# A change to a kernel

A Trainium2 kernel in raw Bass. Each change is traced through the code before it is run; then its result is given, and at the end why.

## The inputs

From the reference program:

~~~python
D_MODEL = 1024
BATCH = 1
SEQ = 128
DEPTH = 2
DEC_BATCH = 1
DEC_SEQ = 256
PAST_LEN = 128
GRID_W = 64
N_MIXERS = 2
N_A_LAYERS = (DEPTH + 1) // 2
N_B_LAYERS = DEPTH // 2
A_HEAD_DIM = 64
A_HEADS = D_MODEL // A_HEAD_DIM
A_KV_HEADS = 4
B_HEAD_DIM = 64
B_HEADS = D_MODEL // (2 * B_HEAD_DIM)
N_EXPERTS = 16
N_GROUPS = 4
EXPERTS_PER_GROUP = N_EXPERTS // N_GROUPS
TOP_K = 2
D_EXPERT = 512
N_MOD = 6
ROPE_THETA = 10000.0
Q_BLOCK = 128
EPS = 1e-6
kernel_name = 'hybrid_diffusion_gqa_diffattn_grouped_moe_step'
_drawn_inputs = setup_inputs
def setup_inputs(seed: int = 0) -> dict:
    key = jax.random.key(seed)
    ks = jax.random.split(key, 32)
    f32 = jnp.float32
    nrm = lambda k, shape, s: jax.random.normal(k, shape, f32) * s
    D = D_MODEL
    return {
        'x_prompt': nrm(ks[0], (BATCH, SEQ, D), 1.0),
        'x_sample': nrm(ks[1], (DEC_BATCH, DEC_SEQ, D), 1.0),
        'cache_k_a': nrm(ks[2], (DEC_BATCH, N_A_LAYERS, PAST_LEN, A_KV_HEADS, A_HEAD_DIM), 1.0),
        'cache_v_a': nrm(ks[3], (DEC_BATCH, N_A_LAYERS, PAST_LEN, A_KV_HEADS, A_HEAD_DIM), 1.0),
        'cache_k_b': nrm(ks[4], (DEC_BATCH, N_B_LAYERS, PAST_LEN, B_HEADS, 2, B_HEAD_DIM), 1.0),
        'cache_v_b': nrm(ks[5], (DEC_BATCH, N_B_LAYERS, PAST_LEN, B_HEADS, 2 * B_HEAD_DIM), 1.0),
        'c': nrm(ks[6], (DEC_BATCH, D), 1.0),
        'c_ctx': nrm(ks[7], (D,), 1.0),
        'w_mod': nrm(ks[8], (DEPTH, D, N_MOD * D), 0.5 * D ** -0.5),
        'b_mod': nrm(ks[9], (DEPTH, N_MOD * D), 0.02),
        'g_attn': 1.0 + nrm(ks[10], (DEPTH, D), 0.02),
        'g_ffn': 1.0 + nrm(ks[11], (DEPTH, D), 0.02),
        'w_qkv_a': nrm(ks[12], (N_A_LAYERS, D, (A_HEADS + 2 * A_KV_HEADS) * A_HEAD_DIM), D ** -0.5),
        'w_o_a': nrm(ks[13], (N_A_LAYERS, A_HEADS * A_HEAD_DIM, D), (A_HEADS * A_HEAD_DIM) ** -0.5),
        'g_q_a': 1.0 + nrm(ks[14], (N_A_LAYERS, A_HEAD_DIM), 0.02),
        'g_k_a': 1.0 + nrm(ks[15], (N_A_LAYERS, A_HEAD_DIM), 0.02),
        'w_qkv_b': nrm(ks[16], (N_B_LAYERS, D, 3 * D), D ** -0.5),
        'w_o_b': nrm(ks[17], (N_B_LAYERS, D, D), D ** -0.5),
        'lam_q1': nrm(ks[18], (N_B_LAYERS, B_HEAD_DIM), 0.1),
        'lam_k1': nrm(ks[19], (N_B_LAYERS, B_HEAD_DIM), 0.1),
        'lam_q2': nrm(ks[20], (N_B_LAYERS, B_HEAD_DIM), 0.1),
        'lam_k2': nrm(ks[21], (N_B_LAYERS, B_HEAD_DIM), 0.1),
        'g_sub_b': 1.0 + nrm(ks[22], (N_B_LAYERS, 2 * B_HEAD_DIM), 0.02),
        'w_router': nrm(ks[23], (D, N_EXPERTS), D ** -0.5),
        'b_router': nrm(ks[24], (N_EXPERTS,), 0.01),
        'w_gate': nrm(ks[25], (DEPTH, N_EXPERTS, D, D_EXPERT), D ** -0.5),
        'w_up': nrm(ks[26], (DEPTH, N_EXPERTS, D, D_EXPERT), D ** -0.5),
        'w_down': nrm(ks[27], (DEPTH, N_EXPERTS, D_EXPERT, D), D_EXPERT ** -0.5),
        'g_final': 1.0 + nrm(ks[28], (D,), 0.02),
    }
def setup_inputs(seed=0):
    import zlib
    import numpy as np
    out = dict(_drawn_inputs(seed))
    spreads = {}
    factors = {'g_attn': 2.943,
     'g_q_a': 8.0,
     'g_k_a': 3.014,
     'lam_q2': 2.893,
     'lam_k2': 2.685,
     'g_sub_b': 25.651,
     'g_final': 7.495,
     'cache_k_a': 8.0,
     'cache_v_a': 8.0,
     'cache_k_b': 8.0,
     'cache_v_b': 8.0}
    for name, (base, spread) in spreads.items():
        noise = np.random.default_rng([zlib.crc32(name.encode()), seed]).standard_normal(out[name].shape)
        drawn = base * np.exp(spread * noise) if base else spread * noise
        out[name] = __import__('jax').numpy.asarray(drawn.astype(out[name].dtype))
    for name, factor in factors.items():
        out[name] = (out[name] * factor).astype(out[name].dtype)
    return out
~~~

## The kernel

This version passes the check below. Parts that the changes do not touch are left out, as marked.

~~~python
from contextlib import ExitStack
import numpy as np
import concourse.bass as bass
from concourse import mybir
F32 = mybir.dt.float32
I32 = mybir.dt.int32
ALU = mybir.AluOpType
ACT = mybir.ActivationFunctionType
X = mybir.AxisListType.X
P = 128
D = 1024
NT = 3
KC = D // P
E = 16
NG = 4
GRID_W = 64
CAP = 64
# ... lines 18 to 20 left out
SLOT = 4096
NSLOT = 6
DEEP = 3
N_MOD = 6
C_ID, C_UP, C_ONE = 0, 128, 256
C_COS, C_SIN = 384, 512
C_REVE, C_REVG, C_THR, C_IOTA = 640, 656, 660, 665
C_TOK = C_IOTA + CAP
# ... lines 29 to 37 left out
C_N = C_BR + E
# ... lines 39 to 67 left out
        col = (tok % GRID_W).astype(np.float32)[:, None] * inv
# ... lines 69 to 79 left out
def hybrid_step_kernel(nc, t_):
    with ExitStack() as ctx:
        def sb(name, shape, dt=F32):
            return ctx.enter_context(nc.sbuf_tensor(name, shape, dt))
        sems = {}
        def S(name):
            if name not in sems:
                sems[name] = ctx.enter_context(nc.semaphore(name))
            return sems[name]
        FIRST = dict(mod_ps=12, cols_turned=1, mod_sb=12, mod_stored=32, ld_gate_attn=32, ld_cache=32, xn_ready=3,
                     xn_turned=6, mod_bias=32, hT_dve=3, hT_act=3, qkv_done=9, qkv_copied=9, qk_ready=3, qk_turned=10, qkT_dve=5,
                     qkT_act=5, state_out=32, s_done=24, nm_ready=24, p_ready=24, p_turned=24, pT_act=24, pT_dve=24,
# ... lines 92 to 99 stand in the diff
        FIRST |= dict(one_hot_main=E // 2, x_picked_main=E // 2 - 1, xT_main=E // 2 - 1, gu_half=E, down_half=E,
                      pick_one=2, row_one=2, turned_one=2, xT_one=2)
        def tile_sem(name, l):
            return S(f"{name}{l}") if name.endswith("_more") else S(name)
        def at(name, l, n):
            if name.endswith("_more"):
                return tile_sem(name, l), n
            return S(name), n + (FIRST[name] if l == 1 else 0)
        mod_d = nc.dram_tensor("mod_scratch", [2, 2, N_MOD * D], F32, kind="Internal").ap()
# ... lines 109 to 113 left out
        cf = sb("cf", [P, C_N])
        modsb = sb("modsb", [P, 12, P])
        cs = sb("cs", [P, KC, 32])
        cvec = sb("cvec", [P, 2, KC])
        colp = sb("colp", [P, 2, 2, KC])
        a1 = sb("a1", [P, 2, KC])
        rope_qk = sb("rope_qk", [P, 2, 2, 2, 64])
        small = sb("small", [P, 16])
        ss = sb("ss", [P, 64])
        rs = sb("rs", [P, 64])
# ... lines 124 to 130 stand in the diff
        eidi = sb("eidi", [P, E], I32)
        rkm = sb("rkm", [P, E * NT])
        rkq = sb("rkq", [P, E * NT])
        rkx = sb("rkx", [P, NT])
        PS = ctx.enter_context(nc.psum_tensor("PS", [P, 8, 512], F32))
        gcol = cf[:, C_G:C_B].rearrange("p (l k) -> p l k", l=2)
        bcol = cf[:, C_B:C_QK].rearrange("p (l m k) -> p l m k", l=2, m=2)
# ... lines 138 to 141 left out
        ident = cf[:, C_ID:C_ID + P]
# ... lines 143 to 148 left out
        hT = r1.rearrange("p (k n) -> p k n", k=KC)
        qT = r1.rearrange("p (k n) -> p k n", k=KC)
        xn = r2.rearrange("p (t n) -> p t n", t=NT)
        q = xn
        k_ = r3.rearrange("p (t n) -> p t n", t=NT)
# ... lines 154 to 160 left out
        zero = gate_flat[:, 1536:2048]
# ... lines 162 to 171 left out
        W_E, W_S = 3072, 3072 + 3 * SLOT
# ... lines 173 to 177 left out
        ys = work[:, W_S + 1024:W_S + 2560].rearrange("p (b n) -> p b n", b=3)
        hotp = work[:, W_S + 2560:W_S + 2944].rearrange("p (t n) -> p t n", t=NT)
        hot1 = modsb[:, 4:7, :]
        hotx = work[:, W_S + 2944:W_S + 3136].rearrange("p (t n) -> p t n", t=NT)
        wE = [ring[:, 0:3, :], ring[:, 3:6, :], work[:, W_E:W_S].rearrange("p (m n) -> p m n", m=3)]
        yk = [ring[:, 4 + k, 0:3072].rearrange("p (t n) -> p t n", t=NT) for k in range(2)]
# ... lines 184 to 189 stand in the diff
        rt = work[:, W_S + 3136:W_S + 4096]
# ... lines 191 to 194 left out
        ahead, takes = (work[:, W_S + 256 * i:W_S + 256 * (i + 1)].rearrange("p (a b) -> p a b", a=E) for i in range(2))
# ... lines 196 to 215 left out
        for kind, l, j, s in jobs:
# ... lines 217 to 223 left out
        for (kind, l, j), s in zip(jobs_b, (3, 0, 1, 2, 4, 5, 3, 0, 1, 2, 4, 5, 3, 4, 0, 1)):
# ... lines 225 to 235 left out
        def _(sp):
# ... lines 237 to 244 left out
            def part(l, i, m, half, before, e=None):
                w = (t_["w_gate"], t_["w_up"], t_["w_down"])[m]
                src = w[l, i:i + 1] if e is None else w[l, bass.ds(e, 1)]
                sp.wait_ge(*before)
                slot = 3 * (i % DEEP) + m
                to, sem = wE[i % DEEP][:, m, 2048 * half:2048 * (half + 1)], (w_second if half else w_ready)[slot]
                if m < 2:
                    src = src.rearrange("a (p k) n -> (a p) k n", k=KC)[:, 4 * half:4 * half + 4, :]
                    sp.dma_start(to.rearrange("p (k n) -> p k n", k=4), src).then_inc(sem, 16)
                else:
                    src = src.rearrange("a (q p) n -> p (a q) n", p=P)[:, 2 * half:2 * half + 2, :]
                    sp.dma_start(to.rearrange("p (q n) -> p q n", q=2), src).then_inc(sem, 16)
            PARTS = ((0, 0), (1, 0), (0, 1), (1, 1), (2, 0), (2, 1))
            def experts(l):
# ... lines 259 to 268 left out
                sp.wait_ge(*at("order_ready", l, 1))
# ... lines 270 to 274 left out
                for s in range(NSLOT):
                    last = max(range(s // 3, E, DEEP))
                    freed[s] = at("gu_main" if s % 3 < 2 else "down_main", l, last + 1)
            sp.dma_start(cvec[:].rearrange("p v k -> p (v k)"), t_["cond"]).then_inc(S("ld_c"), 16)
            for n, (kind, l, j, _s) in enumerate(jobs):
                load(kind, l, j)
                if n == 3:
                    sp.dma_start(lamv.rearrange("p a b -> p (a b)"), t_["lam"]).then_inc(S("ld_lam"), 16)
                if n == 0:
                    sp.dma_start(x[:, 0, :], t_["x_prompt"][0]).then_inc(S("ld_x"), 16)
                    sp.dma_start(x[:, 1:3, :], t_["x_sample"][0].rearrange("(t p) n -> p t n", p=P)).then_inc(S("ld_x"), 16)
# ... lines 286 to 293 stand in the diff
        def _(pool):
# ... lines 295 to 301 stand in the diff
                pool.wait_ge(S("mod_bias"), 64)
                pool.wait_ge(*at("mod_sb", l, 12))
                for vec in range(2):
                    pool.dma_start(mod_d[l, vec].rearrange("(n g c) -> g n c", g=4, c=P)[:, 4:12, :],
                                   modsb[vec:P:32, 4:12, :], accum_op=ALU.add).then_inc(S("mod_stored"), 16)
            def row_bc(dst, l, vec, m, sem):
                pool.dma_start(dst, bc(mod_d[l, vec, m * D:(m + 1) * D])).then_inc(S(sem), 16)
# ... lines 309 to 314 left out
            def states(l):
                n = 256 if l == 0 else 1024
                pool.wait_ge(*at("qkv_copied", l, 9 if l == 0 else 18))
                pool.dma_start(t_[f"state_v{l}"], v[:, 0, 0:n]).then_inc(S("state_out"), 16)
                if l == 0:
                    pool.wait_ge(*at("qk_ready", 0, 1))
                pool.dma_start(t_[f"state_k{l}"], k_[:, 0, 0:n]).then_inc(S("state_out"), 16)
            def ffn_rows(l):
# ... lines 323 to 325 left out
                pool.dma_start(gbc, bc(t_["g_ffn"][l])).then_inc(S("ld_rows"), 16)
# ... lines 327 to 342 left out
            def moe_dmas(l):
                pool.wait_ge(*at("h_stored", l, 48))
                for pair in range(1, E // 2):
# ... lines 346 to 354 stand in the diff
                for par in range(2):
                    pool.wait_ge(*at(f"y_stored{par}", l, 16 * (E - 2)))
                pool.wait_ge(*at("more_stored", l, 1))
                for t in range(NT):
                    for k in range(2):
                        pool.indirect_dma_start(yk[k][:, t, :], None, y_d,
                                                bass.IndirectOffsetOnAxis(ap=rti[:, NT * k + t:NT * k + t + 1], axis=0)
                                                ).then_inc(S(f"ld_y{t}"), 16)
            pool.wait_ge(S("lam_dots"), 1)
# ... lines 364 to 370 stand in the diff
            pool.wait_ge(S("y_cleared"), 16)
# ... lines 372 to 378 stand in the diff
            pool.wait_ge(*at("mod_stored", 1, 32))
# ... lines 380 to 387 stand in the diff
        steps = [(t, pr) for t in range(NT) for pr in range(8)]
# ... lines 389 to 399 left out
        QK_BANK = (1, 3, 5, 6)
# ... lines 401 to 411 left out
        def _(pe):
# ... lines 413 to 416 left out
            def mod_slot(l, j):
# ... lines 418 to 422 left out
                for k in range(KC):
                    for g in range(4):
                        mm = pe.matmul(PS[32 * g:32 * g + 32, 7, 0:P], cs[:, k, :],
                                       ring[:, s, 512 * k + P * g:512 * k + P * (g + 1)], start=(k == 0), stop=(k == KC - 1))
                mm.then_inc(S("mod_ps"), 1)
            def turn_cols(l, bank):
                pe.wait_ge(*at("mod_sb", l, 4))
                for j in range(4):
                    tr = pe.transpose(PS[:, bank, P * j:P * (j + 1)], modsb[:, j, :], ident)
                tr.then_inc(S("cols_turned"), 1)
            def norm_transposes(l, t):
                pe.wait_ge(*at("xn_ready", l, t + 1))
                for half in range(2):
                    g = 2 * t + half
# ... lines 437 to 443 stand in the diff
                        n = NT * j + t
                        if j == 0:
                            ready(t)
# ... lines 447 to 452 stand in the diff
                        if then and j == nslots - 1 and t:
# ... lines 454 to 467 stand in the diff
                    elif b < 3 and what == "q" and l == 0:
# ... lines 469 to 473 left out
                    for c in range(cnt):
                        i = a + c
                        if what == "k":
                            src = kc[:, P * i:P * (i + 1)] if b == 3 else k_[:, b, P * i:P * (i + 1)]
                        else:
                            src = q[:, b, P * i:P * (i + 1)]
                        tr = pe.transpose(PS[:, QK_BANK[n % 4], P * c:P * (c + 1)], src, ident)
                    tr.then_inc(S("qk_turned"), 1)
            def scores(l, i):
# ... lines 483 to 494 left out
                mm.then_inc(S("s_done"), 1)
# ... lines 496 to 568 left out
            def experts(l):
                base = moe_base[l]
                second = [l * len(range(s // 3, E, DEEP)) for s in range(3 * DEEP)]
                def tag(b):
                    return "more" if b else "main"
# ... lines 574 to 603 left out
                def pick_further(e, nth):
# ... lines 605 to 609 left out
                    mm.then_inc(tile_sem("x_picked_more", l), 1)
                    pe.wait_ge(*at("x_row_more", l, nth))
# ... lines 612 to 620 left out
                def gate_up(b, e, nth, between=None):
                    if b:
                        pe.wait_ge(*at("xT_more", l, nth))
# ... lines 624 to 626 left out
                    for k in range(KC):
# ... lines 628 to 632 left out
                        for g in range(2):
                            mm = pe.matmul(PS[64 * g:64 * g + 64, 4 * b + 1, :],
# ... lines 635 to 637 left out
                        if k == 3 and not b:
                            mm.then_inc(S("gu_half"), 1)
                    mm.then_inc(tile_sem(f"gu_{tag(b)}", l), 1)
                def turn_w():
                    pe.wait_ge(*at("hot_scaled", l, 1))
                    for i in range(2):
                        for t in range(NT):
                            for g in range(2):
                                mm = pe.matmul(PS[CAP * g:CAP * (g + 1), 4 + i, P * t:P * (t + 1)],
                                               hotp[:, t, CAP * i:CAP * (i + 1)], ident, start=True, stop=True)
# ... lines 648 to 660 stand in the diff
                        tr = pe.transpose(PS[:, 4 if b else bank, P * c:P * (c + 1)], hE[:, b, P * c:P * (c + 1)], ident)
                    tr.then_inc(tile_sem(f"h_turned_{tag(b)}", l), 1)
                def down(b, e, nth, bank=3):
                    if l == 0 and e == 0 and not b:
# ... lines 665 to 671 stand in the diff
                            weights(2, 1, e)
                        for g in range(2):
                            mm = pe.matmul(PS[64 * g:64 * g + 64, 4 * b + bank, :],
                                           hTt[:, b, f % 2, 64 * (f // 2):64 * (f // 2) + 64],
                                           w[:, 1024 * f + 512 * g:1024 * f + 512 * (g + 1)], start=(f == 0), stop=(f == 3))
                        if f == 1 and not b:
                            mm.then_inc(S("down_half"), 1)
                    mm.then_inc(tile_sem(f"down_{tag(b)}", l), 1)
# ... lines 680 to 684 left out
                for e in range(E):
                    if e < E - 2:
                        nx = pe.value_load(nxi[0:1, e:e + 1], min_val=0, max_val=5)
                        with pe.If(nx > 0):
                            with pe.Fori(0, nx):
                                pe.reg_add(more, more, 1)
                                nth = pe.snap(more)
                                pick_further(e, nth)
                                gate_up(1, e, nth)
                                turn_h(1, nth)
                                down(1, e, nth)
                            pe.nop()
                        with pe.Else():
# ... lines 698 to 703 stand in the diff
                        if l == 0:
# ... lines 705 to 715 left out
                    if e == 0:
# ... lines 717 to 723 stand in the diff
                    mod_slot(0, 1)
                    pe.wait_ge(S("ld_par"), 16)
                    for t in range(NT):
                        norm_transposes(0, t)
# ... lines 728 to 734 stand in the diff
                qk_transposes(l)
                attention(l)
                o_transposes(l)
                project(l, "wo", 2, oT, oT_ready(l), lambda t, l=l: logits(l, t))
# ... lines 739 to 749 left out
        def _(dve):
            chain = [0]
            def link(ins):
                chain[0] += 1
                ins.then_inc(S("dve_chain"), 1)
                dve.wait_ge(S("dve_chain"), chain[0])
            def done(ins, sem, n):
                sem = S(sem) if isinstance(sem, str) else sem
                ins.then_inc(sem, 1)
                dve.wait_ge(sem, n)
            roots = [0]
            def rstd(n, inv_n, o=0):
                roots[0] += 1
# ... lines 763 to 772 stand in the diff
                    dve.wait_ge(S("hT_act"), NT)
                turned = PS[:, bank, :].rearrange("p (m j g v c) -> p m j g v c", m=2, j=2, g=4, c=1)
                for vec in range(2):
                    ins = dve.tensor_tensor(colp[:, vec, :, :].rearrange("p m (j g) -> p m j g", j=2),
                                            turned[:, :, :, :, vec, 0],
                                            bcol[:, l, :, :].rearrange("p m (j g) -> p m j g", j=2), ALU.add)
# ... lines 779 to 786 stand in the diff
                for c in range(4):
                    ins = dve.tensor_scalar(hT[:, c, P * t:P * (t + 1)], PS[:, 2 * t, P * c:P * (c + 1)],
                                            a1[:, vec, c:c + 1], colp[:, vec, 0, c:c + 1], ALU.mult, ALU.add)
                ins.then_inc(S("hT_dve"), 1)
            def rope_tables():
                link(dve.tensor_scalar(gqk[:, 0, :], gqk[:, 0, :], 0.125, None, ALU.mult))
                for w in range(2):
                    for t in range(2):
# ... lines 795 to 799 left out
                        for f in range(2):
                            ins = dve.tensor_tensor(o4[:, :, f, :], s4[:, :, f, :], g4[:, :, 1 - f, :], ALU.mult)
# ... lines 802 to 890 left out
            def sub_norm(t):
                dve.wait_ge(S("o_squared"), 8 * (t + 1))
                rstd(8, 1.0 / P, 8 * t)
                for h in range(8):
                    ins = dve.scalar_tensor_tensor(q[:, t, P * h:P * (h + 1)], q[:, t, P * h:P * (h + 1)],
                                                   rs[:, 8 * t + h:8 * t + h + 1], gsub, ALU.mult, ALU.mult)
                done(ins, "o_ready", t + 1)
            def attention(l):
                n = len(steps)
                for i in range(n + 3):
# ... lines 901 to 908 left out
                    if l == 1 and i in SUB_AT:
                        sub_norm(SUB_AT.index(i))
            def oT_even(l):
                dve.wait_ge(*at("state_out", l, 32))
                for g in range(0, 6, 2):
                    dve.wait_ge(*at("o_turned", l, g + 1))
                    dve.tensor_copy(oT[:, 0:4, P * (g // 2):P * (g // 2 + 1)],
# ... lines 916 to 921 stand in the diff
                        for vec in range(2):
                            ins = dve.scalar_tensor_tensor(sbc[:, vec, 1, :], sbc[:, vec, 1, :], 1.0, gbc, ALU.add, ALU.mult)
                        link(ins)
# ... lines 925 to 933 left out
            def norm_ffn(l, t):
                dve.wait_ge(*at("sq_ffn", l, t + 1))
                rstd(1, 1.0 / D, t)
                vec = min(t, 1)
# ... lines 938 to 1078 left out
            def experts(l):
                more = dve.alloc_register(f"dve_more{l}")
                dve.reg_mov(more, 0)
                def tag(b):
                    return "more" if b else "main"
# ... lines 1084 to 1098 left out
                    dve.tensor_tensor(h4, h4, wq.unsqueeze(3).to_broadcast([P, NT, 2, CAP]), ALU.mult).then_inc(S("hot_scaled"), 1)
# ... lines 1100 to 1127 left out
                def further(e):
                    nx = dve.value_load(nxi[0:1, e:e + 1], min_val=0, max_val=5)
                    with dve.If(nx > 0):
                        with dve.Fori(0, nx):
# ... lines 1132 to 1137 left out
                            dve.tensor_scalar(rkx[:], rkx[:], -float(CAP), None, ALU.add).then_inc(tile_sem("rank_more", l), 1)
# ... lines 1139 to 1176 left out
                places(l)
# ... lines 1178 to 1201 stand in the diff
            dve.wait_ge(S("ld_par"), 16)
            cols(0, 6)
            for t in range(NT):
                hT_even(0, t)
# ... lines 1206 to 1213 left out
            link(dve.tensor_scalar(small[:, 4:5], small[:, 4:5], -lam0, None, ALU.add))
# ... lines 1215 to 1218 left out
            oT_even(0)
# ... lines 1220 to 1236 stand in the diff
            qk_even(1)
            attention(1)
            oT_even(1)
# ... lines 1240 to 1261 stand in the diff
            roots = [0]
            def root(n, o=0):
                roots[0] += 1
                act.wait_ge(S("var_ready"), roots[0])
                act.activation(rs[:, o:o + n], rs[:, o:o + n], ACT.Sqrt).then_inc(S("std_ready"), 1)
            def take_mod(l, j):
                if l == 1 and j in (0, 4):
                    act.wait_ge(S("cols_turned") if j == 0 else S("mod_stored"), 1 if j == 0 else 32)
# ... lines 1270 to 1276 stand in the diff
                    act.wait_ge(*at("xn_turned", l, g + 1))
                    for c in range(4):
                        ins = act.activation(hT[:, 4 + c, P * t:P * (t + 1)], PS[:, g, P * c:P * (c + 1)], ACT.Identity,
                                             scale=a1[:, vec, 4 + c:5 + c], bias=colp[:, vec, 0, 4 + c:5 + c])
                    ins.then_inc(S("hT_act"), 1)
            def take_qkv(l, js):
                for j in js:
                    for t in range(NT):
                        act.wait_ge(*at("qkv_done", l, NT * j + t + 1))
                        src = PS[:, 2 * t, :]
                        if j < 2 and l == 0:
                            ins = act.copy(q[:, t, 512 * j:512 * (j + 1)].rearrange("p (r f d) -> p f r d", r=4, f=2),
                                           src.rearrange("p (f r d) -> p f r d", f=2, r=4))
                        elif j < 2:
                            ins = act.mul(q[:, t, 512 * j:512 * (j + 1)], src, 0.125)
                        elif l == 0:
                            act.copy(k_[:, t, 0:256], src[:, 0:256])
                            ins = act.copy(v[:, t, 0:256], src[:, 256:512])
                        elif j < 4:
                            ins = act.copy(k_[:, t, 512 * (j - 2):512 * (j - 1)], src)
                        else:
                            ins = act.copy(v[:, t, 512 * (j - 4):512 * (j - 3)], src)
                        ins.then_inc(S("qkv_copied"), 1)
            def square_heads(name, src, nh, o, copied):
                act.wait_ge(S("qkv_copied"), copied)
                for t in range(NT):
                    n = nh * 64
                    act.activation(sqb[:, o + n * t:o + n * (t + 1)], src[:, t, 0:n], ACT.Square).then_inc(S(name), 1)
            def qk_odd(l):
                for n, (what, b, a, cnt) in enumerate(qk_groups(l)):
                    if n % 2 == 1:
                        act.wait_ge(*at("qk_turned", l, n + 1))
                        src = PS[:, QK_BANK[n % 4], 0:P * cnt].rearrange("p (c n) -> p c n", c=cnt)
                        act.copy((kT if what == "k" else qT)[:, a:a + cnt, P * b:P * (b + 1)], src).then_inc(S("qkT_act"), 1)
# ... lines 1311 to 1361 left out
            def route(l):
                for t in range(NT):
                    act.wait_ge(*at("x_attn", l, NT + t + 1))
                    act.activation(junk[t], x[:, t, :], ACT.Square, accum_out=ss[:, t:t + 1]).then_inc(S("sq_ffn"), 1)
# ... lines 1366 to 1372 left out
                    act.copy(hTr[:, t % 2, 1, :], PS[:, 3 if t % 2 == 0 else 7, :]).then_inc(S("hr_act"), 1)
                act.wait_ge(*at("lg_ready", l, 1))
                act.activation(R(48, 48), R(48, 48), ACT.Sigmoid).then_inc(S("sig_ready"), 1)
            def experts(l):
                act.wait_ge(*at("pick_one", l, 1))
                act.copy(ys[:, 0, :], PS[:, 0, :]).then_inc(S("row_one"), 1)
# ... lines 1379 to 1384 left out
                HALVES = 32
                if l == 0:
                    act.wait_ge(S("y_cleared"), 16)
                act.copy(ss[0:1, 20:21], cf[0:1, 0:1]).then_inc(S("y_main"), 1)
                act.copy(ss[0:1, 21:22], cf[0:1, 0:1]).then_inc(tile_sem("y_more", l), 1)
                act.copy(ss[0:1, 22:23], cf[0:1, 0:1]).then_inc(tile_sem("y_stored_more", l), HALVES)
                def tag(b):
                    return "more" if b else "main"
                def silu(b, nth):
# ... lines 1394 to 1403 stand in the diff
                    act.wait_ge(*at(f"y_{tag(b)}", l, nth + 1))
                    rows = y_rows[c:c + 1] if isinstance(c, int) else y_rows[bass.ds(c, 1)]
                    for g in range(2):
                        act.dma_start(rows[:, g].rearrange("a s n -> (a s) n"),
                                      ys[CAP * g:CAP * (g + 1), buf, :]).then_inc(sem, 16)
                def further(e):
                    nx = act.value_load(nxi[0:1, e:e + 1], min_val=0, max_val=5)
                    with act.If(nx > 0):
                        with act.Fori(0, nx):
                            reg = act.snap(more)
                            silu(1, reg + 1)
                            act.wait_ge(tile_sem("y_stored_more", l), reg * HALVES + HALVES)
# ... lines 1416 to 1420 left out
                def store_y(p):
                    if p > 1:
                        act.wait_ge(*at(f"y_stored{p % 2}", l, HALVES * (p // 2)))
# ... lines 1424 to 1429 left out
                store_y(E - 3)
# ... lines 1431 to 1442 stand in the diff
            act.wait_ge(S("ld_x"), 32)
            for t in range(NT):
                square("attn", junk[t], t)
            for j in range(4):
                take_mod(0, j)
            hT_odd(0, range(NT))
            act.wait_ge(S("lam_dots"), 1)
            act.activation(small[:, 2:4], small[:, 0:2], ACT.Exp).then_inc(S("lam_exp"), 1)
            for l in range(2):
# ... lines 1452 to 1466 left out
                if l == 0:
# ... lines 1468 to 1478 stand in the diff
_OUTS = [("y_prompt", (128, 1024)), ("y_sample", (256, 1024)), ("state_k0", (128, 256)), ("state_v0", (128, 256)),
# ... lines 1480 to 1502 left out
~~~

## The check

Each version is built for the chip and then run in the instruction-level simulator with its race detector on. The run must end, and the outputs must be finite and agree with the reference within bounds. A version can fail by a data race, a semaphore race, a deadlock, NaN or inf, wrong values, a read of memory that it has not written, or a refusal by the build. The simulator fills memory that was never written with NaN and refuses most reads of bytes that still belong to an earlier tile. The race detector takes semaphore waits and drains, with what follows from them, as order. Queue order serves between TensorE's matmuls and transposes, except in the row-tile case below; on another engine it does not order a compute instruction's write after an earlier compute instruction's read, whatever the distance. It also counts as data races, when nothing orders them, two engines on one PSUM bank and 32-partition quadrant, reads included; two matmuls from different row tiles of one tiling mode into one bank and quadrant; and two Pool instructions in which different Q7 cores both read or both write the same 16 partitions, the cores being counted from each operand's start partition. A wait on an engine's compute instruction covers its earlier compute instructions. Most reads of SBUF or PSUM bytes last written under another tensor's name are refused, padding included.

## Change 1, to the kernel above

~~~diff
--- before.py
+++ after.py
@@ -92,8 +92,8 @@
                      o_done=24, o_copied=24, o_ready=3, o_turned=6, oT_dve=3, oT_act=3, wo_done=6, wo_copied=6, x_attn=6,
                      sq_attn=3, sq_ffn=3, ld_rows=80, ld_gate_ffn=32, h_ready=3, hr_turned=6, hr_dve=3,
                      hr_act=3, logits=3, lg_ready=1, sig_ready=1, oh_ready=1, ranks=1, nx_ready=1, order_ready=1, ranks_ready=1, rows_ready=1,
-                     x_moe=3, y_main=E + 1, y_stored0=16 * (E - 2), y_stored1=16 * (E - 2),
-                     more_stored=1, hot_scaled=1, w_turned=1, wT_ready=1, joined=3, ld_y0=32, ld_y1=32,
+                     x_moe=1, y_main=E - 1, y_gated=4, x_kept=2, r_ready=2, ld_gate_join=64, y_stored0=16 * (E - 2), y_stored1=16 * (E - 2),
+                     more_stored=1, hot_scaled=1, w_turned=1, wT_ready=1, joined=2, joined_first=1, ld_y0=32, ld_y1=32,
                      ld_y2=32, y_scaled=3, h_stored=48, idx_main=E // 2 - 1, idx_ready=E // 2 - 1,
                      x_rows=16 * (E // 2 - 1))
         FIRST |= {f"{x}_main": E for x in ("gu", "silu", "h", "h_turned", "hT", "down")}
@@ -124,7 +124,7 @@
         nm = sb("nm", [P, 2, 2])
         sm = sb("sm", [P, 4, 2])
         rsm = sb("rsm", [P, 4, 2])
-        work = sb("work", [P, 19456])
+        work = sb("work", [P, 19520])
         rti = sb("rti", [P, 6], I32)
         nxi = sb("nxi", [P, E], I32)
         idxi = sb("idxi", [P, E // 2], I32)
@@ -184,6 +184,8 @@
         gate_ffn = [ring[:, 4 + vec, 3072:4096] for vec in range(2)]
         wT = [xTx.rearrange("p k n -> p (k n)")[:, 0:NT * P], modsb[:].rearrange("p a b -> p (a b)")[:, D:D + NT * P]]
         JOIN = (2, 4, 6)
+        gate_join = work[:, W_S + 3136:W_S + 4160].rearrange("p (v n) -> p v n", v=2)
+        ygate = [[ys[:, 0, :], ys[:, 1, :]], [ys[:, 2, :], modsb[:].rearrange("p a b -> p (a b)")[:, 0:512]]]
         gfin = ring[:, 3, 0:D]
         xrow = modsb[:].rearrange("p a b -> p (a b)")[:, 0:D]
         xro = modsb[:].rearrange("p a b -> p (a b)")[:, D:D + 512]
@@ -286,8 +288,11 @@
                     sp.dma_start(cf[:], t_["params"]).then_inc(S("ld_par"), 16)
             experts(0)
             for kind, l, j in jobs_b:
+                if (kind, j) == ("qkv", 1):
+                    sp.wait_ge(*at("ld_y2", 0, 32))
                 if (kind, j) == ("qkv", 4):
-                    sp.wait_ge(S("x_moe"), NT)
+                    sp.wait_ge(*at("x_moe", 0, 1))
+                    sp.wait_ge(*at("joined", 0, NT - 1))
                 load(kind, l, j)
             experts(1)
         @block.gpsimd
@@ -295,7 +300,7 @@
             def bc(ap1d):
                 return ap1d.partition_broadcast(P)
             pool.memset(cs[:], 0.0).then_inc(S("cs_zero"), 1)
-            pool.memset(zero, 0.0).then_inc(S("zero_ready"), 1)
+            pool.memset(zero, 0.0).then_inc(S("cs_zero"), 1)
             for l in range(2):
                 pool.dma_start(mod_d[l], t_["b_mod"][l].partition_broadcast(2)).then_inc(S("mod_bias"), 32)
             def mod_store(l):
@@ -346,9 +351,14 @@
                     gather_x(l, pair)
                 if l == 1:
                     pool.wait_ge(*at("gu_main", 1, E - 2))
-                    pool.dma_start(gfin, bc(t_["g_final"])).then_inc(S("ld_gf"), 16)
+                    pool.dma_start(gfin, bc(t_["g_final"])).then_inc(S("ld_gate_ffn"), 16)
                 pool.wait_ge(*at("gu_main", l, E - 2))
                 pool.wait_ge(*at("down_main", l, E - 2))
+                for vec in range(2):
+                    for g in range(2):
+                        col = 5 * D + 512 * g
+                        pool.dma_start(gate_join[CAP * g:CAP * (g + 1), vec, :],
+                                       mod_d[l, vec, col:col + 512].partition_broadcast(CAP)).then_inc(S("ld_gate_join"), 16)
                 for vec in range(2):
                     row_bc(gate_ffn[vec], l, vec, 5, "ld_gate_ffn")
                 pool.wait_ge(*at("rows_ready", l, 1))
@@ -364,7 +374,7 @@
             cache(0)
             mod_store(0)
             states(0)
-            pool.wait_ge(S("zero_ready"), 1)
+            pool.wait_ge(S("cs_zero"), 2)
             pool.dma_start(y_d[(E - 2) * CAP:].rearrange("r n -> (r n)").rearrange("(p c n) -> p c n", p=P, n=512),
                            zero.unsqueeze(1).to_broadcast([P, XT + 2, 512])).then_inc(S("y_cleared"), 16)
             pool.wait_ge(*at("mod_stored", 0, 32))
@@ -372,7 +382,8 @@
             ffn_rows(0)
             store_h(0)
             moe_dmas(0)
-            pool.wait_ge(*at("x_moe", 0, 3))
+            pool.wait_ge(*at("x_moe", 0, 1))
+            pool.wait_ge(*at("joined", 0, NT - 1))
             cache(1)
             states(1)
             mod_store(1)
@@ -380,8 +391,8 @@
             ffn_rows(1)
             store_h(1)
             moe_dmas(1)
-            for t in range(NT):
-                pool.wait_ge(S("y_ready"), t + 1)
+            for n, t in enumerate((1, 0, 2)):
+                pool.wait_ge(S("y_ready"), n + 1)
                 dst = t_["y_prompt"] if t == 0 else t_["y_sample"][P * (t - 1):P * t, :]
                 pool.dma_start(dst, yk[0][:, t, :]).then_inc(S("y_out"), 16)
             pool.wait_ge(S("y_out"), 16 * NT)
@@ -437,7 +448,15 @@
                     for c in range(4):
                         tr = pe.transpose(PS[:, g, P * c:P * (c + 1)], xn[:, t, P * (4 * half + c):P * (4 * half + c + 1)], ident)
                     tr.then_inc(S("xn_turned"), 1)
-            def project(l, kind, nslots, lhs, ready, then=None):
+            def carry(t):
+                for g in range(2):
+                    pe.matmul(PS[:, JOIN[t] + g, :], ident, x[:, t, 512 * g:512 * (g + 1)], start=True, stop=False)
+            def add_rows(l, t):
+                pe.wait_ge(*at("r_ready", l, t))
+                for g in range(2):
+                    mm = pe.matmul(PS[:, JOIN[t] + g, :], ident, yk[0][:, t, 512 * g:512 * (g + 1)], start=False, stop=True)
+                mm.then_inc(S("joined"), 1)
+            def project(l, kind, nslots, lhs, ready, then=None, within=None):
                 for j in range(nslots):
                     s = slot_ready(kind, l, j)
                     for t in range(NT):
@@ -447,6 +466,8 @@
                         else:
                             pe.wait_ge(*at(f"{kind}_copied", l, n - NT + 1))
                         for k in range(KC):
+                            if within and j == 0 and k == KC - 2:
+                                within(t)
                             mm = pe.matmul(PS[:, 2 * t, :], lhs[:, k, P * t:P * (t + 1)], ring[:, s, 512 * k:512 * (k + 1)],
                                            start=(k == 0), stop=(k == KC - 1))
                         mm.then_inc(S(f"{kind}_done"), 1)
@@ -454,14 +475,23 @@
                             then(t - 1)
             def hT_ready(l):
                 def f(t):
-                    if l == 1:
-                        for u in ((0, 1), (), (2,))[t]:
-                            norm_transposes(1, u)
+                    if l == 1 and t == 0:
+                        norm_transposes(1, 0)
+                        add_rows(0, 1)
+                    if l == 1 and t == 1:
+                        add_rows(0, 2)
                     pe.wait_ge(*at("hT_dve", l, t + 1))
                     pe.wait_ge(*at("hT_act", l, t + 1))
                 return f
+            def next_transposes(t):
+                if t < 2:
+                    if t == 1:
+                        pe.wait_ge(S("x_kept"), 1)
+                    norm_transposes(1, t + 1)
             def qk_transposes(l):
                 pe.wait_ge(*at("ld_cache", l, 32))
+                if l == 1:
+                    pe.wait_ge(S("x_kept"), 2)
                 for n, (what, b, a, cnt) in enumerate(qk_groups(l)):
                     if b == 0 and l == 1:
                         pe.wait_ge(*at("qkv_copied", 1, 12))
@@ -648,13 +678,15 @@
                     mm.then_inc(S("w_turned"), 1)
                 def join(i):
                     pe.wait_ge(*at("wT_ready", l, 1))
-                    pe.wait_ge(*at("y_main", l, E + i))
                     for t in range(NT):
+                        vec = min(t, 1)
+                        pe.wait_ge(*at("y_gated", l, 3 + vec if i else 2))
                         for g in range(2):
                             mm = pe.matmul(PS[:, JOIN[t] + g, :], wT[i][CAP * g:CAP * (g + 1), P * t:P * (t + 1)],
-                                           ys[CAP * g:CAP * (g + 1), i, :], start=(i == 0), stop=(i == 1))
-                        if i == 1:
-                            mm.then_inc(S("joined"), 1)
+                                           ygate[vec][i][CAP * g:CAP * (g + 1), :], start=(i == 0 and t == 0),
+                                           stop=(i == 1 and t == 0))
+                        if i == 1 and t == 0:
+                            mm.then_inc(S("joined_first"), 1)
                 def turn_h(b, nth, bank=2):
                     pe.wait_ge(*at(f"h_{tag(b)}", l, nth))
                     for c in range(2):
@@ -665,7 +697,8 @@
                         pe.wait_ge(S("cols_ready"), 2)
                     weights(2, 0, e)
                     pe.wait_ge(*at(f"hT_{tag(b)}", l, nth))
-                    pe.wait_ge(*at(f"y_{tag(b)}", l, nth))
+                    if b or e < E - 1:
+                        pe.wait_ge(*at(f"y_{tag(b)}", l, nth))
                     w = wE[e % DEEP][:, 2, :]
                     for f in range(4):
                         if f == 2:
@@ -698,6 +731,9 @@
                             pe.nop()
                     if e % 2 == 0 and 0 < e < E - 2:
                         index_pair(e // 2 + 1)
+                    if e == E - 1:
+                        carry(2)
+                        carry(1)
                     gate_up(0, e, e + 1, (lambda: join(0)) if e == E - 1 else None)
                     if e == 0:
                         index_pair(1)
@@ -717,7 +753,11 @@
                         turn_one(1)
                     if e >= E - 3:
                         down(0, e, e + 1, 3 if e < E - 1 else 1)
+                if l == 1:
+                    add_rows(1, 1)
                 join(1)
+                if l == 1:
+                    add_rows(1, 2)
             for l in range(2):
                 if l == 0:
                     mod_slot(0, 0)
@@ -728,7 +768,7 @@
                     mod_slot(0, 2)
                     mod_slot(0, 3)
                     turn_cols(0, 6)
-                project(l, "qkv", 3 if l == 0 else 6, hT, hT_ready(l))
+                project(l, "qkv", 3 if l == 0 else 6, hT, hT_ready(l), within=next_transposes if l else None)
                 if l == 0:
                     for slot in MOD_BEFORE:
                         mod_slot(*slot)
@@ -763,10 +803,13 @@
                 dve.tensor_scalar(rs[:, o:o + n], ss[:, o:o + n], inv_n, EPS, ALU.mult, ALU.add).then_inc(S("var_ready"), 1)
                 dve.wait_ge(S("std_ready"), roots[0])
                 link(dve.reciprocal(rs[:, o:o + n], rs[:, o:o + n]))
+            def summed(t):
+                return PS[:, JOIN[t]:JOIN[t] + 2, :].rearrange("p b n -> p (b n)")
             def norm_attn(l, t):
                 dve.wait_ge(*at("sq_attn", l, t + 1))
                 rstd(1, 1.0 / D, t)
-                dve.tensor_scalar(xn[:, t, :], x[:, t, :], rs[:, t:t + 1], None, ALU.mult).then_inc(S("xn_ready"), 1)
+                src = summed(t) if l and t else x[:, t, :]
+                dve.tensor_scalar(xn[:, t, :], src, rs[:, t:t + 1], None, ALU.mult).then_inc(S("xn_ready"), 1)
             def cols(l, bank):
                 dve.wait_ge(*at("cols_turned", l, 1))
                 if l == 1:
@@ -779,8 +822,8 @@
                 done(ins, "cols_ready", l + 1)
                 for vec in range(2):
                     ins = dve.scalar_tensor_tensor(a1[:, vec, :], colp[:, vec, 1, :], 1.0, gcol[:, l, :], ALU.add, ALU.mult)
-                ins.then_inc(S("a1_ready" if l == 0 else "a1_ready_b"), 1)
-                dve.wait_ge(S("a1_ready" if l == 0 else "a1_ready_b"), 1)
+                ins.then_inc(S("a1_ready"), 1)
+                dve.wait_ge(S("a1_ready"), l + 1)
             def hT_even(l, t):
                 vec = min(t, 1)
                 dve.wait_ge(*at("xn_turned", l, 2 * t + 1))
@@ -916,6 +959,8 @@
                                     PS[:, g, :].rearrange("p (c n) -> p c n", c=4)).then_inc(S("oT_dve"), 1)
             def attn_to_ffn(l):
                 dve.wait_ge(*at("ld_gate_attn", l, 32))
+                if l == 1:
+                    dve.wait_ge(S("x_kept"), 2)
                 for j in range(2):
                     if j == 1:
                         dve.wait_ge(*at("ld_rows", l, 80))
@@ -1178,24 +1223,38 @@
                 rows(l)
                 for e in range(2, E):
                     expert(e)
-            def add_rows(l, t):
+                    if e == E - 2:
+                        keep_gated(l, 0)
+            def keep_gated(l, i):
+                dve.wait_ge(*at("down_main", l, E - 1 + i))
+                dve.wait_ge(*at(f"y_stored{i}", l, 16 * (E - 2)))
+                if i == 0:
+                    dve.wait_ge(*at("more_stored", l, 1))
+                    dve.wait_ge(*at("ld_gate_join", l, 64))
+                for vec in range(2):
+                    dve.tensor_tensor(ygate[vec][i], PS[:, 1 if i else 3, :], gate_join[:, vec, :],
+                                      ALU.mult).then_inc(S("y_gated"), 1)
+            def weighted(l, t):
                 dve.wait_ge(*at("y_scaled", l, t + 1))
+                if t == 0:
+                    dve.wait_ge(*at("ld_gate_ffn", l, 48 if l else 32))
                 link(dve.scalar_tensor_tensor(yk[0][:, t, :], yk[1][:, t, :], small[:, 11 + t:12 + t],
                                               yk[0][:, t, :], ALU.mult, ALU.add))
-                link(dve.tensor_tensor(yk[0][:, t, :], yk[0][:, t, :], gate_ffn[min(t, 1)], ALU.mult))
-                link(dve.tensor_tensor(x[:, t, :], x[:, t, :], yk[0][:, t, :], ALU.add))
-            def add_joined(l, t):
-                dve.wait_ge(*at("joined", l, t + 1))
-                src = PS[:, JOIN[t]:JOIN[t] + 2, :].rearrange("p b n -> p (b n)")
-                link(dve.tensor_tensor(yk[0][:, t, :], src, gate_ffn[min(t, 1)], ALU.mult))
-                done(dve.tensor_tensor(x[:, t, :], x[:, t, :], yk[0][:, t, :], ALU.add), *at("x_moe", l, t + 1))
+                last = dve.tensor_tensor(yk[0][:, t, :], yk[0][:, t, :], gate_ffn[min(t, 1)], ALU.mult)
+                if t:
+                    last.then_inc(S("r_ready"), 1)
+                else:
+                    link(last)
+                    link(dve.tensor_tensor(x[:, 0, :], x[:, 0, :], yk[0][:, 0, :], ALU.add))
+            def add_first(l):
+                dve.wait_ge(*at("joined_first", l, 1))
+                done(dve.tensor_tensor(x[:, 0, :], x[:, 0, :], summed(0), ALU.add), *at("x_moe", l, 1))
             def last_norm(t):
-                dve.wait_ge(S("sq_final"), t + 1)
+                dve.wait_ge(S("sq_attn"), 2 * NT + 1 + (1, 0, 2).index(t))
                 rstd(1, 1.0 / D, t)
-                dve.scalar_tensor_tensor(yk[0][:, t, :], x[:, t, :], rs[:, t:t + 1], gfin,
+                dve.scalar_tensor_tensor(yk[0][:, t, :], summed(t) if t else x[:, 0, :], rs[:, t:t + 1], gfin,
                                          ALU.mult, ALU.mult).then_inc(S("y_ready"), 1)
-            dve.memset(small[:], 0.0).then_inc(S("small_zero"), 1)
-            dve.wait_ge(S("small_zero"), 1)
+            link(dve.memset(small[:], 0.0))
             dve.wait_ge(S("ld_x"), 32)
             for t in range(NT):
                 norm_attn(0, t)
@@ -1220,17 +1279,15 @@
             attn_to_ffn(0)
             route(0)
             experts(0)
-            dve.wait_ge(*at("ld_gate_ffn", 0, 32))
-            add_rows(0, 0)
-            add_rows(0, 1)
-            add_joined(0, 0)
-            add_joined(0, 1)
+            weighted(0, 0)
+            keep_gated(0, 1)
+            add_first(0)
+            weighted(0, 1)
             norm_attn(1, 0)
+            hT_even(1, 0)
             norm_attn(1, 1)
-            hT_even(1, 0)
-            add_rows(0, 2)
+            weighted(0, 2)
             hT_even(1, 1)
-            add_joined(0, 2)
             norm_attn(1, 2)
             hT_even(1, 2)
             qk_norm_rope(1)
@@ -1240,22 +1297,22 @@
             attn_to_ffn(1)
             route(1)
             experts(1)
-            dve.wait_ge(*at("ld_gate_ffn", 1, 32))
-            dve.wait_ge(S("ld_gf"), 16)
-            add_rows(1, 0)
-            add_rows(1, 1)
-            add_joined(1, 0)
-            add_joined(1, 1)
+            weighted(1, 0)
+            weighted(1, 1)
+            keep_gated(1, 1)
+            weighted(1, 2)
+            add_first(1)
+            last_norm(1)
             last_norm(0)
-            add_rows(1, 2)
-            last_norm(1)
-            add_joined(1, 2)
             last_norm(2)
         @block.scalar
         def _(act):
-            def square(tag, dst, t):
-                act.activation(dst, x[:, t, :], ACT.Square, accum_out=ss[:, t:t + 1]).then_inc(S(f"sq_{tag}"), 1)
+            def square(tag, dst, t, src=None):
+                act.activation(dst, x[:, t, :] if src is None else src, ACT.Square,
+                               accum_out=ss[:, t:t + 1]).then_inc(S(f"sq_{tag}"), 1)
                 root(1, t)
+            def summed(t):
+                return PS[:, JOIN[t]:JOIN[t] + 2, :].rearrange("p b n -> p (b n)")
             def scale_y(l, t):
                 act.wait_ge(*at(f"ld_y{t}", l, 32))
                 act.activation(yk[0][:, t, :], yk[0][:, t, :], ACT.Identity, scale=small[:, 8 + t:9 + t]).then_inc(S("y_scaled"), 1)
@@ -1270,7 +1327,7 @@
                 act.wait_ge(*at("mod_ps", l, j + 1))
                 act.copy(modsb[:, j, :], PS[:, 7, 0:P]).then_inc(S("mod_sb"), 1)
             def hT_odd(l, ts):
-                act.wait_ge(S("a1_ready" if l == 0 else "a1_ready_b"), 1)
+                act.wait_ge(S("a1_ready"), l + 1)
                 for t in ts:
                     g = 2 * t + 1
                     vec = min(t, 1)
@@ -1394,10 +1451,6 @@
                     act.wait_ge(*at(f"gu_{tag(b)}", l, nth))
                     act.activation(sg[:, b, :], PS[:, 4 * b + 1, 0:256], ACT.Silu).then_inc(tile_sem(f"silu_{tag(b)}", l), 1)
                 y_rows = y_d.rearrange("(c s) (g n) -> c g s n", s=CAP, g=2)
-                def keep_y(i):
-                    act.wait_ge(*at("down_main", l, E - 1 + i))
-                    act.wait_ge(*at(f"y_stored{i}", l, HALVES * (E // 2 - 1)))
-                    act.activation(ys[:, i, :], PS[:, 1 if i else 3, :], ACT.Copy).then_inc(S("y_main"), 1)
                 def take_y(b, buf, nth, c, sem):
                     act.wait_ge(*at(f"down_{tag(b)}", l, nth))
                     act.activation(ys[:, buf, :], PS[:, 4 * b + 3, :], ACT.Copy).then_inc(tile_sem(f"y_{tag(b)}", l), 1)
@@ -1431,12 +1484,10 @@
                 silu(0, E - 1)
                 act.wait_ge(tile_sem("y_stored_more", l), act.snap(more) * HALVES + HALVES)
                 act.copy(ss[0:1, 23:24], cf[0:1, 0:1]).then_inc(S("more_stored"), 1)
-                keep_y(0)
                 silu(0, E)
-                scale_y(l, 0)
-                keep_y(1)
-                scale_y(l, 1)
-                scale_y(l, 2)
+                act.activation(ss[0:1, 24:25], cf[0:1, C_ONE:C_ONE + 1], ACT.Sqrt)
+                for t in range(NT if l else 2):
+                    scale_y(l, t)
             act.wait_ge(S("ld_c"), 16)
             act.wait_ge(S("cs_zero"), 1)
             act.activation(cs[:, :, 0:2], cvec[:].rearrange("p v k -> p k v"), ACT.Silu).then_inc(S("cs_ready"), 1)
@@ -1468,11 +1519,21 @@
                     for slot in MOD_BY_RANKS:
                         take_mod(*slot)
                 experts(l)
-                for t in range(NT):
-                    act.wait_ge(*at("x_moe", l, t + 1))
-                    square("attn" if l == 0 else "final", k_[:, t, :] if l == 0 else yk[1][:, t, :], t)
-                    if l == 0 and t:
-                        hT_odd(1, (0, 1) if t == 1 else (2,))
+                if l == 0:
+                    act.wait_ge(*at("x_moe", 0, 1))
+                    square("attn", k_[:, 0, :], 0)
+                    hT_odd(1, (0,))
+                    for t in range(1, NT):
+                        act.wait_ge(*at("joined", 0, t))
+                        square("attn", k_[:, t, :], t, summed(t))
+                        act.copy(x[:, t, :], summed(t)).then_inc(S("x_kept"), 1)
+                        if t == 1:
+                            scale_y(0, 2)
+                        hT_odd(1, (t,))
+                else:
+                    for n, t in enumerate((1, 0, 2)):
+                        act.wait_ge(*(at("joined", 1, (t + 1) // 2) if t else at("x_moe", 1, 1)))
+                        square("attn", yk[1][:, t, :], t, summed(t) if t else None)
 _INS = ['x_prompt', 'x_sample', 'cache_k_a', 'cache_v_a', 'cache_k_b', 'cache_v_b', 'c', 'c_ctx', 'w_mod', 'b_mod',
         'g_attn', 'g_ffn', 'w_qkv_a', 'w_o_a', 'g_q_a', 'g_k_a', 'w_qkv_b', 'w_o_b', 'lam_q1', 'lam_k1', 'lam_q2',
         'lam_k2', 'g_sub_b', 'w_router', 'b_router', 'w_gate', 'w_up', 'w_down', 'g_final']
~~~

### Trace

**Step 1. The diff in order.**
- FIRST: `x_moe=1`, `y_main=E - 1`, `y_gated=4`, `x_kept=2`, `r_ready=2`, `ld_gate_join=64`, `joined=2`, `joined_first=1`.
- `work` grows to 19520 columns; `gate_join` covers W_S+3136..W_S+4160; `ygate` names ys 0, 1, 2 and modsb columns 0:512.
- sp: waits on `ld_y2` before qkv 1, and on `x_moe` and `joined` before qkv 4.
- pool: the zero memset signals `cs_zero`; `gfin` signals `ld_gate_ffn`; four `gate_join` loads; new waits before `cache(1)`; outputs go in order 1, 0, 2.
- PE: `carry`, `add_rows`, `within`, `next_transposes`; `join` reads gated rows and accumulates onto x in banks 4..7; `down` at e=15 drops its y wait.
- DVE: `summed`, `norm_attn` from PSUM, `a1_ready` merged, `keep_gated`, `weighted`, `add_first`, `last_norm`, and a new order at both layer ends.
- ACT: `keep_y` removed, an extra Sqrt, squares over PSUM, `act.copy(x[:, t, :], summed(t))` with `x_kept`.

**Step 2. Space and aliases.** W_S = 3072 + 12288 = 15360, and W_S + 4160 = 19520, exactly the new width. The growth is 256 bytes per partition. `gate_join` lies over `rt` (W_S+3136..W_S+4096). Its loads follow `down_main` 14, and the printed `rows(l)` runs before `expert(2)` on DVE. Whether a later expert reads `rt` is in left-out lines.

**Step 3. Merged semaphores.** `cs_zero`: ACT wants 1 for the first memset and pool wants 2, both increments coming from Pool. `a1_ready` is waited at l + 1, that is 1 and 2. `ld_gate_ffn`: layer 0 gives 32, layer 1 gives 16 + 32 = 48, and the wait is 32 + 48 = 80, the full sum. `sq_attn`: 3 at the start, 6 after layer 0, then `last_norm` waits 7, 8, 9 for t = 1, 0, 2, matching the ACT order. These counts agree.

**Step 4. y_main and y_gated.** `y_main` gets one initial increment plus 14 from the stored experts, 15 = E - 1. `down` at e=14 waits 15. `down` at e=15 goes to bank 1, after `turn_h` has waited for `h_main` 16. `y_gated` gets 2 from `keep_gated(l, 0)` and 2 from `keep_gated(l, 1)`. `join(0)` waits 2, `join(1)` waits 3 for vec 0 and 4 for vec 1. Layer 1 adds 4 to each.

**Step 5. Is each gated buffer free when written?** ys 0 and ys 1 wait for `y_stored0` and `y_stored1` at 224, which is 7 stores of 32. ys 2 waits for `more_stored`. modsb 0:512 is overwritten after `down_main` 16. The operands are legal: DVE reads one PSUM tensor and one SBUF tensor into SBUF, all starting at partition 0.

**Step 6. Bank groups at the join.** JOIN gives banks 2,3 for t=0, 4,5 for t=1, 6,7 for t=2. `carry(2)` and `carry(1)` use start=True on 6,7 and 4,5. `join(0)` starts only t=0, whose bank 3 was read by `keep_gated(l, 0)` and is covered by `y_gated` 2. `join(1)` and `add_rows` then add. The carry matmuls have K=128 and the join matmuls use two 64-row tiles. The two g values write different banks and both follow the carry. Could `carry(1)` overwrite `turn_w`'s output in banks 4,5 before it is copied to `wT`? The carry itself waits for nothing, while `wT_ready` is waited later in `join`. The call of `turn_w` and the copy are left out, so this stays undecided.

**Step 7. Layer-0 handover, deadlock run by hand.** DVE: `weighted(0, 0)`, `keep_gated(0, 1)`, `add_first(0)` (PE's `join(1)` meets `joined_first`), `weighted(0, 1)` (`r_ready` 1), `norm_attn(1, 0)`. PE: `norm_transposes(1, 0)`, `add_rows(0, 1)` (`joined` 1), hT waits, k = 0..5, then `norm_transposes(1, 1)` needing `xn_ready` 2 of this layer. DVE reaches that after `hT_even(1, 0)`, with ACT's square on `joined` 1. At t=1 PE runs `add_rows(0, 2)`, needing `r_ready` 2; ACT's `scale_y(0, 2)` comes after its copy for t=1 and waits on nothing later. No cycle shows.

**Step 8. Banks reused by the transposes.** `norm_transposes(1, 1)` writes banks 2,3, read by `add_first` before `xn_ready` 2. `norm_transposes(1, 2)` writes banks 4,5 after `x_kept` 1 and `xn_ready` 3. The qk transposes touch bank 6 after `x_kept` 2. PE is thus held behind both readers. What remains is the two readers against each other.

**Step 9. Who reads banks 4,5 for t=1, and in what order?** On ACT the sequence is `act.wait_ge(*at("joined", 0, t))`, the Square over `summed(t)`, then `root(1, t)` inside `square`, and then `act.copy(x[:, t, :], summed(t)).then_inc(S("x_kept"), 1)`. On DVE, `norm_attn(1, 1)` waits `sq_attn` 5 (the Square is finished), sends `var_ready`, waits `std_ready`, does the reciprocal and issues `tensor_scalar(xn[:, t, :], src, ...)` with `src = summed(1)`.
The Square and the DVE read are ordered by `sq_attn`. Is the copy ordered with the DVE read? `std_ready` is raised by the Sqrt, which precedes the copy on ACT, so DVE's wait on it does not cover the copy. `x_kept` is waited by PE and by DVE in `attn_to_ffn(1)`, long after. In the other direction ACT waits for no `xn_ready`; its next dependence on it is `xn_turned` in `hT_odd(1, (t,))`, after the copy. Nothing orders the two.

**Step 10. Does this count and does it overlap?** Both read all 128 partitions of banks 4 and 5. The Trainium skill's page "PSUM — Partial Sum Buffer" states that a ScalarE read with a VectorE read on one bank and quadrant raises the collision error and mostly returns wrong data. The check counts reads too. In time, the copy starts straight after the Sqrt and streams 1024 elements, while DVE needs only one small reciprocal before it starts on the same banks.

**Step 11. Same place at t=2, and the last layer.** For t=2 the ACT copy of banks 6,7 again follows `root`, and `norm_attn(1, 2)` reads the same banks, with `weighted(0, 2)` and `hT_even(1, 1)` already behind it. In layer 1 there is no copy: ACT only squares, and `last_norm` waits for that square through `sq_attn`, so those reads are ordered.

**Step 12. Weighing.** The counts and the handover close where printed. The unordered ACT and DVE reads of `summed(1)` are on every schedule, since no semaphore links them; the `carry(1)` question is only possible. The forecast is a PSUM bank conflict between the ACT copy and the DVE normalisation at the layer 0 to layer 1 handover, reported as a data race.

Verdict before the run: it fails with a data race (chance of passing: 5 in 100).

### Result

The version failed with a data race.

~~~text
PsumBankConflict: PSUM bank conflict (core 0): DVE READ(PS) and the earlier Activation READ(PS) both use PSUM bank 4, partitions 0-31, and nothing orders them: the earlier instruction is Activation instruction #230 and engine DVE is only synchronized with Activation instructions through #229.
Prior Instruction I-11375 : ACT TensorCopy out=[dt.float32@x_set+1024:[[3072, 128], [1, 1024]]] in=[dt.float32@PS_set+2048:[[4096, 128], [1, 1024]]]  update:S[x_kept]++1
Current Instruction I-8697 : DVE TensorScalarPtr wait:S[dve_chain]>=126 out=[dt.float32@work_set+4096:[[19520, 128], [1, 1024]]] in=[dt.float32@PS_set+2048:[[4096, 128], [1, 1024]], dt.float32@rs_set+1:[[64, 128], [1, 1]]] op0=AluOpType.mult reverse0=False op1=AluOpType.bypass reverse1=False apply_transpose=False is_tensor_scalar_addr=False is_scalar_tensor_tensor=False is_tensor_tensor_scan=False negate_second_output=False  update:S[xn_ready]++1
~~~

## Trying a fix

Step 9 found it: Activation #230 is the `x_kept` copy, DVE covers #229, and I-8697 is `norm_attn(1, 1)`. Norms need `x_kept` after `rstd`. Step 11 missed layer 1: `joined` rises before `join(1)` adds t=1, and `(t + 1) // 2` gives t=2 count 1.

~~~diff
--- before.py
+++ after.py
@@ -754,8 +754,7 @@
                     if e >= E - 3:
                         down(0, e, e + 1, 3 if e < E - 1 else 1)
+                join(1)
                 if l == 1:
                     add_rows(1, 1)
-                join(1)
-                if l == 1:
                     add_rows(1, 2)
             for l in range(2):
@@ -809,4 +808,6 @@
                 dve.wait_ge(*at("sq_attn", l, t + 1))
                 rstd(1, 1.0 / D, t)
+                if l and t:
+                    dve.wait_ge(S("x_kept"), t)
                 src = summed(t) if l and t else x[:, t, :]
                 dve.tensor_scalar(xn[:, t, :], src, rs[:, t:t + 1], None, ALU.mult).then_inc(S("xn_ready"), 1)
@@ -1533,5 +1534,5 @@
                 else:
                     for n, t in enumerate((1, 0, 2)):
-                        act.wait_ge(*(at("joined", 1, (t + 1) // 2) if t else at("x_moe", 1, 1)))
+                        act.wait_ge(*(at("joined", 1, t) if t else at("x_moe", 1, 1)))
                         square("attn", yk[1][:, t, :], t, summed(t) if t else None)
 _INS = ['x_prompt', 'x_sample', 'cache_k_a', 'cache_v_a', 'cache_k_b', 'cache_v_b', 'c', 'c_ctx', 'w_mod', 'b_mod',
~~~

The copy follows the Sqrt that `rstd` already awaited, so the new wait closes no cycle and orders both t=1 and t=2. In layer 1 the rows now follow `join(1)`, so `joined` 3 and 4 each mark a complete sum, with totals unchanged. `weighted(1, 2)` precedes `add_first(1)` and needs neither count. The carry in layer 0 lies before the reported point. The remaining risk is a fault in left-out lines that layer 1 alone reaches. Chance of passing: 82 in 100.

The patched version passed the check.

The pass confirms that `x_kept` orders the ACT copy before the DVE read for t=1 and t=2. It cures that fault at the source, but the patched version was not run on a chip. The norm now gives up its overlap with the copy, and layer 1 gives up `add_rows(1, 1)` ahead of `join(1)`. The layer 1 hunks follow from the code. No run tested them alone or showed their fault, so they are not proven separately.

## Why change 1 failed

Two engines may not access one PSUM bank and quadrant unordered, reads included; the check's text states this rule. Before the change DVE alone read the joined sum, in `add_joined`, and both the ACT square and the normalisation read `x` in SBUF. A chip can be harmed too, when the two reads overlap: by the skill page that step 10 names, overlapping ScalarE and VectorE reads raise the collision error and mostly return wrong data.

The trace in hindsight. The forecast was right, and step 9 decided it. Step 11 is true that the ACT square and the DVE read are ordered with each other through `sq_attn`, but it does not check the square against PE's writes. In layer 1 the squares for t=1 and t=2 both waited for `joined` 3, which `add_rows(1, 1)` raised before the last additions to either sum, so they could meet unfinished sums (not run). Step 12's "The counts and the handover close where printed" is false for that reason. In the patched version both `add_rows` calls follow `join(1)`, and the waits are for 3 and 4. Steps 2 and 6 left doubts on left-out lines; `carry(1)` and `gate_join` are unchanged in the patched version, which passed, and that settles those doubts for the checker only.

To carry over. When an edit lets two engines read a PSUM sum directly, list every read on each engine and, for each pair on different engines that shares a bank and quadrant, find what orders it, directly or through other waits. Include a second read placed after the signal. When matmuls are reordered, check that the completion signal sits on the last one that adds to the bank or on a later one, and that each reader waits for a count that covers its own sum.
